# A change to a kernel

A Trainium2 kernel in raw Bass. Each change is traced through the code before it is run; then its result is given, and at the end why.

## The inputs

From the reference program:

~~~python
D_MODEL = 1024
BATCH = 1
SEQ = 128
DEPTH = 2
DEC_BATCH = 1
DEC_SEQ = 256
PAST_LEN = 128
GRID_W = 64
HEAD_DIM = 64
N_Q_HEADS = 8
N_KV_HEADS = 2
GROUP = N_Q_HEADS // N_KV_HEADS
ATT_W = N_Q_HEADS * HEAD_DIM
KV_W = N_KV_HEADS * HEAD_DIM
N_FREQ = HEAD_DIM // 4
ROPE_THETA = 10000.0
CONV_W = 512
POOL_W = 512
POOL_SIZES = (2, 4, 8, 16)
POOL_GROUPS = 4
POOL_GC = POOL_W // POOL_GROUPS
N_BRANCH = 4
BRANCH_W = 512
D_FF = -(-(8 * D_MODEL) // (3 * 256)) * 256
BLOCK = 128
WINDOW = 128
EPS = 1e-6
NEG = -1e30
kernel_name = "hybrid_diffusion_prefix_trunk_step"
_drawn_inputs = setup_inputs
def setup_inputs(seed: int = 0) -> dict:
    key = jax.random.key(seed)
    ks = jax.random.split(key, 32)
    n = lambda k, s, sc: jax.random.normal(k, s, jnp.float32) * sc
    n_in = 2 * ATT_W + 4 * KV_W + 3 * CONV_W + POOL_W + N_BRANCH * D_MODEL
    cshape = (DEC_BATCH, DEPTH, PAST_LEN, N_KV_HEADS, HEAD_DIM)
    return {
        'x_prompt': n(ks[0], (BATCH, SEQ, D_MODEL), 1.0),
        'x_sample': n(ks[1], (DEC_BATCH, DEC_SEQ, D_MODEL), 1.0),
        'cache_k_attn': n(ks[2], cshape, 1.0),
        'cache_v_attn': n(ks[3], cshape, 1.0),
        'cache_k_win': n(ks[4], cshape, 1.0),
        'cache_v_win': n(ks[5], cshape, 1.0),
        'c': n(ks[6], (DEC_BATCH, D_MODEL), 1.0),
        'c_ctx': n(ks[7], (D_MODEL,), 1.0),
        'w_mod': n(ks[8], (DEPTH, D_MODEL, 6 * D_MODEL), 0.5 * D_MODEL ** -0.5),
        'b_mod': n(ks[9], (DEPTH, 6 * D_MODEL), 0.01),
        'g_mix': 1.0 + n(ks[10], (DEPTH, D_MODEL), 0.02),
        'g_ffn': 1.0 + n(ks[11], (DEPTH, D_MODEL), 0.02),
        'w_in': n(ks[12], (DEPTH, D_MODEL, n_in), D_MODEL ** -0.5),
        'gq_attn': 1.0 + n(ks[13], (DEPTH, HEAD_DIM), 0.02),
        'gk_attn': 1.0 + n(ks[14], (DEPTH, HEAD_DIM), 0.02),
        'gq_win': 1.0 + n(ks[15], (DEPTH, HEAD_DIM), 0.02),
        'gk_win': 1.0 + n(ks[16], (DEPTH, HEAD_DIM), 0.02),
        'sink_win': n(ks[17], (DEPTH, N_Q_HEADS), 0.5),
        'conv_w': n(ks[18], (DEPTH, 3, CONV_W), 3 ** -0.5),
        'pool_w': n(ks[19], (DEPTH, POOL_GROUPS, POOL_GC, POOL_GC), POOL_GC ** -0.5),
        'pool_scale': 1.0 + n(ks[20], (DEPTH, POOL_W), 0.1),
        'w_branch': n(ks[21], (DEPTH, N_BRANCH, BRANCH_W, D_MODEL), BRANCH_W ** -0.5),
        'w_out': n(ks[22], (DEPTH, D_MODEL, D_MODEL), D_MODEL ** -0.5),
        'w_gate_up': n(ks[23], (DEPTH, D_MODEL, 2 * D_FF), D_MODEL ** -0.5),
        'w_down': n(ks[24], (DEPTH, D_FF, D_MODEL), D_FF ** -0.5),
    }
def setup_inputs(seed=0):
    import zlib
    import numpy as np
    out = dict(_drawn_inputs(seed))
    spreads = {}
    factors = {'cache_k_attn': 6.536,
     'cache_v_attn': 5.238,
     'cache_k_win': 5.266,
     'cache_v_win': 4.307,
     'b_mod': 3.164,
     'g_mix': 2.835,
     'g_ffn': 7.342,
     'gq_attn': 8.0,
     'gk_attn': 2.848,
     'gq_win': 8.0,
     'gk_win': 2.725,
     'sink_win': 8.0,
     'pool_scale': 2.87}
    for name, (base, spread) in spreads.items():
        noise = np.random.default_rng([zlib.crc32(name.encode()), seed]).standard_normal(out[name].shape)
        drawn = base * np.exp(spread * noise) if base else spread * noise
        out[name] = __import__('jax').numpy.asarray(drawn.astype(out[name].dtype))
    for name, factor in factors.items():
        out[name] = (out[name] * factor).astype(out[name].dtype)
    return out
~~~

## The kernel

This version passes the check below. Parts that the changes do not touch are left out, as marked.

~~~python
from contextlib import ExitStack
import numpy as np
import concourse.bass as bass
import concourse.mybir as mybir
P = 128
F32 = mybir.dt.float32
F32R = mybir.dt.float32r
ALU = mybir.AluOpType
ACT = mybir.ActivationFunctionType
AXX = mybir.AxisListType.X
DEPTH = 2
D = 1024
DC = D // P
T_LAT, T_CTX = 256, 128
T = T_LAT + T_CTX
# ... lines 16 to 37 left out
RING = 4
SLAB = 2048
LAT, CTX = slice(0, T_LAT), slice(T_LAT, T)
HALF_SWAP = [i ^ N_FREQ for i in range(32)]
V_BMOD, V_GMIX, V_GFFN, V_CONV, V_PSC, V_GAIN = 0, 48, 56, 64, 76, 80
NV = 84
NVX = NV + 4
M_SH1, M_SC1, M_G1, M_SH2, M_SC2, M_G2 = range(0, 48, 8)
# ... lines 46 to 74 left out
DOTS = 34
GATE_SLABS, GATE_DOTS = 5, 14
# ... lines 77 to 85 left out
def plan():
    units, slab_of = [], []
    def add(kind, indices, K, slab):
        slab_of.append(slab)
        for j, i in enumerate(indices):
            units.append(dict(kind=kind[j] if isinstance(kind, tuple) else kind, i=i, K=K,
                              part=j, slab=len(slab_of) - 1, shape=slab[0]))
# ... lines 93 to 122 left out
    U = len(units)
# ... lines 124 to 132 left out
    for i, at in reversed(list(enumerate((6, 7, 7, 7, 8, 9, 10, 11, 12, 13)))):
# ... lines 134 to 192 left out
        for at, what, y in ((F + 4 + 2 * x, "dot_", x), (F + 5 + 2 * x, "load_", x + 2)):
# ... lines 194 to 196 left out
        at = base["down"] + 1 + 2 * (x - 20)
# ... lines 198 to 206 left out
UNITS, SLABS, HOOKS, MID, BASE, LAST_UNIT, GATE_HOOKS = plan()
U, S = len(UNITS), len(SLABS)
# ... lines 209 to 236 left out
def columns(arrays):
    def cols(a):
        return a.reshape(DEPTH, -1, P)
    gains = [np.tile(arrays[n], (1, 2))[:, None, :] for n in ("gq_attn", "gk_attn", "gq_win", "gk_win")]
    swapped = [g[:, :, np.arange(P) ^ N_FREQ] for g in gains]
    v = np.concatenate([cols(arrays[n]) for n in ("b_mod", "g_mix", "g_ffn", "conv_w", "pool_scale")] + gains + swapped, axis=1)
# ... lines 243 to 248 left out
N_F, N_D = BASE["a"], BASE["down"]
assert U % RING == 0 and S % RING == 0
class Signal:
    def __init__(self, sem, per_layer, before=0, step=1):
        self.sem, self.per_layer, self.before, self.step = sem, per_layer, before, step
    def __call__(self, l, k):
        return self.sem, (l * self.per_layer + (k + self.before + 1)) * self.step
class Steps:
    def __init__(self, sem, sizes, name):
        self.sem, self.sizes, self.name = sem, sizes, name
# ... lines 259 to 271 left out
def program(nc, io, sizes):
    with ExitStack() as ctx:
        base = (nc.sbuf_base + 63) // 64 * 64
        top = base
        def place(name, shape, dt=F32, at=None):
            nonlocal top
            size = (2 if dt == mybir.dt.bfloat16 else 4) * int(np.prod(shape[1:]))
            size = (size + 31) // 32 * 32
            if at is None:
                at, top = top, top + size
            place.end = at + size
            return nc.alloc_sbuf_tensor_at(name, shape, dt, offset=at)
        raw = place("raw", [P, RING, SLAB])
        w_hi = place("w_hi", [P, RING, DC * P], F32R)
        w_lo = place("w_lo", [P, RING, DC * P], F32R)
# ... lines 287 to 292 stand in the diff
        br_hi = place("br_hi", [P, 16, T], F32R, at=G)
        br_lo = place("br_lo", [P, 16, T], F32R, at=G + 16 * T * 4)
        Z = G + 2 * 16 * T * 4
        merged = place("merged", [P, DC, T], at=Z)
        gate_t = place("gate_t", [P, 4, T], at=Z + DC * T * 4)
        assert place.end <= top
        Q1 = G + 8 * T * 4
        q_sq = place("q_sq", [P, 2, T], at=Q1)
        q_raw = place("q_raw", [P, 3, T], at=place.end)
        k_lo0 = place("k_lo0", [P, PAST + T], F32R, at=place.end)
        assert place.end - (PAST + T) * 4 >= Q1 + 4 * T * 4
        pw = place("pw", [P, CC, P], at=place.end)
        assert place.end <= Q1 + 8 * T * 4
        ZL = 1 + T_LAT + 1 + T_CTX + 1
        PL = 16 + T_LAT + 16 + T_CTX + 16
        pin = place("pin", [P, 2, PL], at=Z)
        ps_a = place("ps_a", [P, PL], at=place.end)
        ps_b = place("ps_b", [P, PL], at=place.end)
        cz = place("cz", [P, ZL], at=place.end)
        cy = place("cy", [P, 2, ZL - 1], at=place.end)
        cu = place("cu", [P, 2, T], at=place.end)
        cgb = place("cgb", [P, 2, T], at=place.end)
        assert place.end <= top, (place.end, top)
        nx = place("nx", [P, 4, T], at=Z)
        nf = place("nf", [P, 4, T], at=place.end)
        c_raw = place("c_raw", [2 * DC, P], at=G)
        cond_sg = place("cond_sg", [2 * DC, 2, P], at=place.end)
        start_w = place("start_w", [P, 4, SLAB], at=place.end)
        assert place.end <= Z
# ... lines 322 to 325 left out
        x_acc = place("x_acc", [P, T], at=place.end)
# ... lines 327 to 332 left out
        q_mix = place("q_mix", [P, 4, T], at=place.end)
        k_past = place("k_past", [P, 2, KVW], at=place.end)
        q_rot = place("q_rot", [P, T_LAT], at=place.end)
        k_out = place("k_out", [P, 2, KVW], at=place.end)
        assert place.end <= top
        mod_w = place("mod_w", [P, 2, SLAB], at=q_at + 3 * T * 4)
        next_row = place("next_row", [P, 2, 2 * P], at=place.end)
# ... lines 340 to 352 left out
        vec_all = place("vec_all", [P, DEPTH, NVX])
        vec = place("vec", [P, NVX])
        modc = place("modc", [P, 48, 2])
        gain = place("gain", [P, 2, DC, 2])
# ... lines 357 to 377 left out
        tr = psum("tr", [P, 2, 512])
        def signal(name, per_layer, before=0, step=1):
            return Signal(ctx.enter_context(nc.semaphore(name)), per_layer, before, step)
# ... lines 381 to 386 left out
        unit_done = signal("unit_done", U, before=RING)
        x_stat = signal("x_stat", 2)
        x_bcast = signal("x_bcast", 2)
# ... lines 390 to 402 left out
        hi_ready = signal("hi_ready", U)
        h_hi_ready = signal("h_hi_ready", 16)
# ... lines 405 to 424 left out
        ff_hi = signal("ff_hi", FC)
        cond_tanh = signal("cond_tanh", 0)
        lo_ready = signal("lo_ready", U, before=8)
        vec_ready = signal("vec_ready", 1)
# ... lines 429 to 434 stand in the diff
        k_ready = signal("k_ready", 2)
        past_split = signal("past_split", 2)
        qk_split = signal("qk_split", 10)
        v_ready = signal("v_ready", 2)
# ... lines 439 to 446 left out
        dot_both = signal("dot_both", 0, before=1)
        dot_ready = signal("dot_ready", DOTS // 2, before=1)
        cond_row_ready = signal("cond_row_ready", 0)
        gain_ready = signal("gain_ready", 5)
# ... lines 451 to 478 left out
        vals_in = signal("vals_in", 1, step=16 * 2)
# ... lines 480 to 500 left out
        def gate_dot(l, i):
            return (GATE_DOTS + DOTS) * l + i
        def own_dot(l, i):
            return gate_dot(l, GATE_DOTS) + (0 if l else OWN_FIRST) + i
        def next_dot(i):
            return GATE_DOTS + (i if i < OWN_FIRST else i + 8)
# ... lines 507 to 521 left out
        def load_mod(engine, w, l, at, done):
            rows = io["w_mod_pack"][l, at].rearrange("a p c -> p (a c)")
            for part in (slice(SLAB // 2, SLAB), slice(0, SLAB // 2)):
                engine.dma_start(w[:, part], rows[:, part]).then_inc(done, 16)
        def weights_of(n, to):
            u = UNITS[n]
            K, j, slot = u["K"], u["part"], u["slab"] % RING
# ... lines 529 to 533 left out
        def load_x(engine, s):
            part = slice(2 * s, 2 * s + 2)
            engine.dma_start(x[:, part, :].rearrange("p c t -> p (c t)"),
                             io["x_t"][:, part, :].rearrange("p c t -> p (c t)")).then_inc(x_in[s].sem, 16)
        @block.sync
        def _(sp):
            def slab(l, s, it=0, per=0):
                slot = s % RING
                layer = l % DEPTH if s < 2 and not isinstance(l, int) else l
                before, wrap = (s - RING) % S, U if s < RING else 0
                sp.wait_ge(*lo_ready(l, LAST_UNIT[before] - wrap + it * (2 * per)))
                dst, done = raw[:, slot, :], slab_in[slot].sem
# ... lines 546 to 548 left out
                for part in (slice(0, half), slice(half, 2 * half)):
                    sp.dma_start(dst[:, part], rows[:, part]).then_inc(done, 16)
# ... lines 551 to 596 left out
            for d in range(DC):
                sp.wait_ge(*x_ready(DEPTH - 1, 8 + d))
                sp.dma_start(io["y_t"][:, d, :], x[:, d, :]).then_inc(y_stored.sem, 16)
            sp.wait_ge(*kv_stored(DEPTH - 1, 0))
            sp.wait_ge(*y_stored(0, DC - 1))
        @block.tensor
        def _(pe):
            def parts(n, k):
                K = UNITS[n]["K"]
# ... lines 606 to 629 left out
            def unit(l, n, it=0, per=0):
                u = UNITS[n]
                pe.wait_ge(*lo_ready(l, n + it * per))
                first, last = u.get("first", True), u.get("last", True)
# ... lines 634 to 665 left out
            def normed_chunk(l, n, which, k):
                pe.wait_ge(*h_hi_ready(l, 8 * which + k))
# ... lines 668 to 673 left out
                pe.wait_ge(*h_ready(l, 8 * which + k))
# ... lines 675 to 679 left out
            def statistics(l, which):
                pe.wait_ge(*x_summed(l, 7 * which - 1))
                pe.wait_ge(*x_squared(l, 8 * which - 1))
                for t in range(TT):
                    part = slice(P * t, P * t + P)
# ... lines 685 to 691 left out
            def broadcast(l, which):
                pe.wait_ge(*x_rs_ready(l, which))
                for t in range(TT):
                    ins = pe.transpose(tr[:, 0, P * t:P * t + P], x_rs[:, t:t + 1].broadcast_to([P, P]), ident)
                ins.then_inc(x_bcast.sem, 1)
# ... lines 697 to 710 left out
            def hook(l, what, i, it):
# ... lines 712 to 744 left out
                elif what == "kout":
                    pe.wait_ge(*k_ready(l, i))
                    claim(0)
                    pe.transpose(tr[:, 0, 0:P], q_mix[:, i, CTX], ident).then_inc(k_turned.sem, 1)
                    reader[0] = k_out_ready(l, i)
                elif what == "cache":
                    pe.wait_ge(*past_in(l, 0))
                    claim(0)
                    pe.transpose(tr[:, 0, 0:P], k_past[:, i, :], ident).then_inc(past_turned.sem, 1)
# ... lines 754 to 813 left out
            def start_chunk(k, units=range(N_Q, N_Q + 3)):
                pe.wait_ge(*h_ready(0, k))
# ... lines 816 to 858 left out
            for l in range(DEPTH):
# ... lines 860 to 887 left out
                for k in range(DC):
                    normed_chunk(l, N_F, 1, k)
                unit(l, N_F + 3)
                with pe.Fori(0, 4) as it:
                    for n in range(N_F + 4, N_F + 12):
                        unit(l, n, it, 8)
                        after(l, n, it)
                for n in range(N_F + 36, N_D):
                    unit(l, n)
                    after(l, n)
                for n in range(N_D, U):
                    if n < N_D + 8 and n % 2 == 0:
                        pe.wait_ge(*ff_split(l, UNITS[n]["k0"] + UNITS[n]["K"] - 1))
                    unit(l, n)
                if l < DEPTH - 1:
# ... lines 903 to 910 left out
        def _(act):
# ... lines 912 to 918 left out
            def post(l, n, it=0, per=0):
# ... lines 920 to 922 left out
                if kind in ("out", "proj", "b", "gc"):
                    if kind == "b":
                        k = i + it * 4
                        act.wait_ge(*ff_prod(l, k))
                        c = bass.ds(k, 1) if per else slice(i, i + 1)
# ... lines 928 to 937 stand in the diff
                    if i >= 2:
                        act.wait_ge(*q_stat(l, i - 2))
                    act.activation(q_sq[:, i % 2, :], ps, ACT.Square)
                    if i >= 3:
# ... lines 942 to 949 left out
                elif kind == "pv":
# ... lines 951 to 954 left out
                    act.copy(pin[:, i % 2, 16:16 + T_LAT], ps[:, LAT])
                    act.copy(pin[:, i % 2, 32 + T_LAT:32 + T], ps[:, CTX]).then_inc(pool_in.sem, 1)
                elif kind == "gate":
# ... lines 958 to 963 left out
                    act.activation(gate_t[:, i % 4, :], ps, ACT.Tanh, scale=0.5).then_inc(gate_ready.sem, 1)
                elif kind == "a":
                    act.activation(ff_t[:, i % 2, :], ps, ACT.Tanh, scale=0.5).then_inc(ff_tanh.sem, 1)
# ... lines 967 to 969 left out
            def square(l, k):
                act.wait_ge(*x_ready(l, k))
                if k % 8 == 1:
                    act.wait_ge(*x_stat(l, k // 8))
# ... lines 974 to 979 stand in the diff
                        act.wait_ge(*attn_ready(l, NA - 1))
                    else:
                        act.wait_ge(*mod_sum(0, i - 1))
                    load_mod(act, gate_w[:, :], l, slice(8 + i, 9 + i), mod_in.sem)
                elif what == "cond_gate":
                    act.wait_ge(*attn_ready(l, NA - 1))
                    act.wait_ge(*kv_stored(l, 0))
                    act.dma_start(cond_all[:, :, :].rearrange("p c k -> p (c k)"),
                                  cond_row.rearrange("c k -> (c k)").unsqueeze(0).broadcast_to([P, 2 * D])).then_inc(cond_in.sem, 16)
                elif what == "load_gate":
                    if l or i >= 2:
                        act.wait_ge(*dot_both(0, gate_dot(l, i) - 2))
# ... lines 992 to 998 left out
                elif what == "load_next":
                    j = i + it * 4
                    act.wait_ge(*dot_both(0, next_dot(i) - 2 + it * 4))
                    load_chunk(act, mod_t[:, i % 2, :], (l + 1) % DEPTH, bass.ds(j, 1) if i < 6 else slice(i, i + 1),
# ... lines 1003 to 1009 left out
                elif what == "kout":
                    act.wait_ge(*k_turned(l, i))
                    act.copy(k_out[:, i, :], tr[:, 0, 0:P]).then_inc(k_out_ready.sem, 1)
                elif what == "cache":
                    act.wait_ge(*past_turned(l, i))
                    act.copy(k_hi[:, i, 0:PAST], tr[:, 0, 0:P]).then_inc(past_hi.sem, 1)
# ... lines 1016 to 1019 left out
                elif what == "scores":
# ... lines 1021 to 1025 left out
                    for n, c in enumerate(cs):
                        for g in range(2):
                            k, r = len(cs) * g + n, 2 * t + g
                            ins = act.activation(prob[:, i % 2, g, nk * n:nk * n + nk], sc[:, g, nk * n:nk * n + nk], ACT.Exp,
                                                 scale=q_rs[:, 2 + 4 * m + c, r:r + 1], bias=s_nm[i % 2][:, k:k + 1],
# ... lines 1031 to 1034 left out
                elif what == "probsT":
# ... lines 1036 to 1041 left out
                    act.copy(prob_t[:, i % 2, :, 0:nb, :], tr[:, :, 0:P * nb].rearrange("p g (b q) -> p g b q", b=nb))\
# ... lines 1043 to 1046 left out
                elif what == "conv":
                    act.wait_ge(*conv_ready(l, i))
                    act.copy(br_hi[:, i, LAT], cy[:, i % 2, 0:T_LAT])
                    act.copy(br_hi[:, i, CTX], cy[:, i % 2, T_LAT + 1:T + 1]).then_inc(conv_hi.sem, 1)
                elif what == "poolsplit":
                    act.wait_ge(*pooled(l, i))
                    n = BASE["pv"] + 8 * (i // 2) + i % 2
                    act.activation(br_hi[:, 4 + i, :], bank[:, (n + 1) % RING, 0:T], ACT.Identity,
# ... lines 1055 to 1068 stand in the diff
                    high(l, which, d)
                    if which == 0 and d == 4:
                        split(l, LOOKAHEAD)
            def slot(l, n, it=0, per=0):
                if n + LOOKAHEAD >= U:
                    if l < DEPTH - 1:
                        split(l + 1, n + LOOKAHEAD - U)
                elif n:
                    split(l, n + LOOKAHEAD, it, per)
                run_hooks(act, l, n, it, hook, ("cond_gate", "load_gate", "load", "mod", "load_next", "load_own"), MID[n])
                post(l, n, it, per)
            for s in range(2):
                load_x(act, s)
            act.dma_start(sink[:, :, :].rearrange("p l h -> p (l h)"),
                          io["sink_win"].rearrange("l h -> (l h)").unsqueeze(0).broadcast_to([P, DEPTH * NQ]))\
                .then_inc(sink_in.sem, 16)
            act.wait_ge(*cond_cols_in(0, 0))
            act.activation(cond_t[:, 0, :], cond_t[:, 1, :], ACT.Tanh, scale=0.5).then_inc(cond_tanh.sem, 1)
            act.wait_ge(*cond_rows_in(0, 1))
            act.activation(cond_sg[:, 0, :], c_raw[:, :], ACT.Tanh, scale=0.5).then_inc(cond_tanh.sem, 1)
# ... lines 1089 to 1096 left out
                if k >= 2:
                    act.wait_ge(*start_col(0, k - 2))
                act.copy(next_row[:, k % 2, :], start_bank[k % 4][:, 0:2 * P]).then_inc(start_row_ready.sem, 1)
            start_row(0)
# ... lines 1101 to 1122 stand in the diff
                    slot(l, n)
                for it in range(2):
                    for n in range(N_AC, N_AC + 16):
                        slot(l, n, it, 16)
                for d in range(4, DC):
                    merged_chunk(l, d)
                for n in range(N_O, N_F):
                    slot(l, n)
                norm(l, 1)
                for n in range(N_F, N_F + 4):
                    slot(l, n)
                with act.Fori(0, 4) as it:
                    for n in range(N_F + 4, N_F + 12):
                        slot(l, n, it, 8)
                for n in range(N_F + 36, U):
                    slot(l, n)
                if l < DEPTH - 1:
                    norm(l + 1, 0)
        @block.vector
        def _(dve):
            chain = Steps(dve_step, sizes, "dve")
            def split(l, n, it=0, per=0):
# ... lines 1145 to 1147 left out
                dve.tensor_tensor(to, src, hi.bitcast(F32), ALU.subtract).then_inc(lo_ready.sem, 1)
            def lo_part(to, x_, hi, scale=None):
                if scale is None:
                    return dve.tensor_tensor(to, x_, hi.bitcast(F32), ALU.subtract)
                return dve.scalar_tensor_tensor(to, x_, scale, hi.bitcast(F32), ALU.mult, ALU.subtract)
            def residual(l, n, k):
# ... lines 1154 to 1156 left out
                if k >= 8:
                    dve.wait_ge(*dot_ready(0, own_dot(l, k - 8) // 2))
                for c, part in enumerate((LAT, CTX)):
                    xs = x[:, k % 8, part]
                    ins = dve.scalar_tensor_tensor(xs, bank[:, b, part], modc[:, g, c:c + 1], xs, ALU.mult, ALU.add)
                ins.then_inc(x_ready.sem, 1)
            def before_split(l, n, it, per):
# ... lines 1164 to 1169 left out
                elif kind == "down" and u["last"]:
                    dve.wait_ge(*unit_done(l, n))
                    residual(l, n, 8 + i)
                elif kind == "b":
                    dve.wait_ge(*unit_done(l, n + it * per))
                    dve.wait_ge(*ff_made[i % 2])
                    dve.tensor_tensor(ff_f[:, i % 2, :], ff_s[:, i % 2, :], ps, ALU.mult).then_inc(ff_prod.sem, 1)
# ... lines 1177 to 1183 left out
                elif kind == "proj":
# ... lines 1185 to 1188 left out
                    if b == 0:
                        dve.scalar_tensor_tensor(merged[:, d, :], t, 1.0, ps, ALU.add, ALU.mult).then_inc(merge_begun.sem, 1)
                    else:
                        dve.scalar_tensor_tensor(t, t, 1.0, ps, ALU.add, ALU.mult).then_inc(merge_product.sem, 1)
# ... lines 1193 to 1231 left out
            def hook(l, what, i, it):
                if what == "sel":
                    dve.wait_ge(*mod_col(0, i))
                    c = slice(16 + 2 * i, 18 + 2 * i)
                    mod_columns(c, sc[:, i % 2, :], 1 + i % 2, vec[:, c], mod_added(0, i), mod_ready.sem)
                elif what in ("dot_gate", "dot_next", "dot_own"):
# ... lines 1238 to 1243 left out
                    if i % 2 == 0:
                        dve.wait_ge(*dot_ready(0, pair - 1))
                    dve.wait_ge(*dot_both(0, j - 1))
                    for c, (sem, value) in enumerate((dot_first(0, j), dot_both(0, j))):
# ... lines 1248 to 1251 left out
                    if i % 2:
# ... lines 1253 to 1261 left out
                        dve.scalar_tensor_tensor(modc[:, c, :], dot_sums[:, :, :], 0.5,
                                                 b.unsqueeze(2).broadcast_to([P, 2, 2]), ALU.mult, ALU.add)\
                            .then_inc(dot_ready.sem, 1)
# ... lines 1265 to 1267 left out
                elif what == "stat":
# ... lines 1269 to 1275 left out
                    if i < 2:
                        dve.tensor_scalar(q_ms[i % 2], ms, EPS, None, ALU.add).then_inc(q_ms_ready.sem, 1)
                    else:
                        dve.tensor_scalar(q_ms[i % 2], ms, EPS, SCALE ** -2, ALU.add, ALU.mult).then_inc(q_ms_ready.sem, 1)
# ... lines 1280 to 1290 left out
                    dve.tensor_tensor(mix[:, LAT], mix[:, LAT], q_rot[:, :], ALU.add).then_inc(q_mixed.sem, 1)
                elif what == "rnorm":
# ... lines 1293 to 1295 left out
                    dve.tensor_tensor(mix, mix, tr[:, 0, 0:T], ALU.mult).then_inc(k_ready.sem, 1)
                elif what == "cache":
                    dve.wait_ge(*past_hi(l, i))
                    lo_part(k_lo[i][:, 0:PAST], tr[:, 0, 0:P], k_hi[:, i, 0:PAST]).then_inc(past_split.sem, 1)
# ... lines 1300 to 1307 left out
                elif what == "scores":
# ... lines 1309 to 1323 left out
                    negated = dve.scalar_tensor_tensor(nm, s_max[:, 0:2 * n].rearrange("p (g c) -> p g c", g=2), -1.0, rs,
                                                       ALU.mult, ALU.mult)
                    if m == 0:
                        negated.then_inc(max_ready.sem, 1)
                    else:
# ... lines 1329 to 1332 left out
                        dve.tensor_tensor(s_sd[:, 0:2 * n].rearrange("p (g c) -> p g c", g=2), nm, two, ALU.subtract)\
                            .then_inc(max_ready.sem, 1)
                elif what == "scale":
# ... lines 1336 to 1339 left out
                    if m:
                        dve.wait_ge(*sink_exp(l, i - NA // 2))
                        s = chain.made(dve.tensor_tensor(total, total, s_se[:, 0:2 * n], ALU.add))
# ... lines 1343 to 1345 left out
                    for k in range(2 * n):
                        v = prob[:, i % 2, k // n, nk * (k % n):nk * (k % n) + nk]
                        ins = dve.tensor_scalar(v, v, s_r[:, k:k + 1], None, ALU.mult)
# ... lines 1349 to 1352 left out
                elif what == "conv":
                    dve.wait_ge(*conv_hi(l, i))
                    lo_part(br_lo[:, i, LAT], cy[:, i % 2, 0:T_LAT], br_hi[:, i, LAT])
                    lo_part(br_lo[:, i, CTX], cy[:, i % 2, T_LAT + 1:T + 1], br_hi[:, i, CTX]).then_inc(conv_split.sem, 1)
                elif what == "pooldiff":
# ... lines 1358 to 1360 left out
                    for at, m in ((16, T_LAT), (32 + T_LAT, T_CTX)):
                        ins = dve.scalar_tensor_tensor(p[:, at:at + m], src[:, at:at + m], 1.0 / w, p[:, at:at + m],
                                                       ALU.mult, ALU.subtract)
                    ins.then_inc(pool_ready.sem, 1)
                elif what == "poolsplit":
                    n = BASE["pv"] + 8 * (i // 2) + i % 2
                    dve.wait_ge(*pool_hi(l, i))
                    lo_part(br_lo[:, 4 + i, :], bank[:, (n + 1) % RING, 0:T], br_hi[:, 4 + i, :],
                            vec[:, V_PSC + i:V_PSC + i + 1]).then_inc(pool_split.sem, 1)
            def mean_square(l, which):
# ... lines 1371 to 1415 stand in the diff
                    before_split(l, n, it, per)
                if n + LOOKAHEAD >= U:
                    if l < DEPTH - 1:
                        split(l + 1, n + LOOKAHEAD - U)
                elif n:
                    split(l, n + LOOKAHEAD, it, per)
                run_hooks(dve, l, n, it, hook, ("sel", "dot_gate", "dot_next", "dot_own"), MID[n])
                if not first:
                    before_split(l, n, it, per)
                after_split(l, n, it, per)
# ... lines 1426 to 1428 left out
            dve.nop().then_inc(dot_ready.sem, 1)
            s = chain.made(dve.memset(cond[:, :, :], 0.0))
            dve.wait_ge(*cond_tanh(0, 0))
            s = chain.made(dve.scalar_tensor_tensor(cond_t[:, 0, :], cond_t[:, 0, :], 1.0, cond_t[:, 1, :], ALU.add, ALU.mult))
            dve.wait_ge(*s)
            for c in range(2):
                dve.tensor_scalar(cond[:, :, c], cond_t[:, 0, DC * c:DC * c + DC], 0.5, None, ALU.mult)\
                    .then_inc(cond_ready.sem, 1)
            dve.wait_ge(*cond_tanh(0, 1))
            dve.scalar_tensor_tensor(cond_sg[:, 1, :], cond_sg[:, 0, :], 1.0, c_raw[:, :], ALU.add, ALU.mult)\
                .then_inc(cond_row_ready.sem, 1)
            for k in range(1, DC):
                dve.wait_ge(*start_squared(0, k))
                if k == 1:
                    dve.tensor_tensor(x_acc[:, :], x_sq[:, 0, :], x_sq[:, 1, :], ALU.add).then_inc(start_added.sem, 1)
                else:
                    dve.wait_ge(*start_added(0, k - 2))
                    dve.tensor_tensor(x_acc[:, :], x_acc[:, :], x_sq[:, k % 2, :], ALU.add).then_inc(start_added.sem, 1)
            def vectors(l, at):
                dve.tensor_copy(vec[:, :], vec_all[:, bass.ds(at, 1), :].rearrange("p a v -> p (a v)"))\
                    .then_inc(vec_ready.sem, 1)
                dve.wait_ge(*vec_ready(l, 0))
            def sinks(at):
                s = chain.made(dve.tensor_scalar(nsink[:, :], sink[:, bass.ds(at, 1), :].rearrange("p a v -> p (a v)"),
                                                 -1.0, None, ALU.mult))
                dve.wait_ge(*s)
            def start_columns(k):
                g = start_group(k)
                dve.wait_ge(*start_col(0, k))
                mod_columns(slice(2 * g, 2 * g + 2), start_bank[k % 4], 2 + k % 4, vec_all[:, 0, 2 * g:2 * g + 2],
                            start_summed(0, k), start_ready.sem)
            mean_square(0, 0)
# ... lines 1461 to 1503 stand in the diff
            dve.wait_ge(*loaded_all(0, 0))
            for l in range(DEPTH):
                for n in range(0, N_AC):
                    slot(l, n)
                for it in range(2):
                    for n in range(N_AC, N_AC + 16):
# ... lines 1510 to 1515 stand in the diff
                norm(l, 1)
                for n in range(N_F, N_F + 4):
                    slot(l, n)
                with dve.Fori(0, 4) as it:
                    chain.enter("ffn", it)
# ... lines 1521 to 1527 stand in the diff
                    vectors(l + 1, (l + 1) % DEPTH)
                    sinks((l + 1) % DEPTH)
                    norm(l + 1, 0)
                    split(l + 1, LOOKAHEAD)
        @block.gpsimd
        def _(pool):
            chain = Steps(pool_step, sizes, "pool")
            def add_square(l, k):
# ... lines 1536 to 1538 left out
                if k % 8 == 1:
                    pool.tensor_tensor(x_acc[:, :], x_sq[:, 0, :], x_sq[:, 1, :], ALU.add).then_inc(x_summed.sem, 2)
                    return
                pool.wait_ge(*x_summed(l, k // 8 * 7 + k % 8 - 1))
                pool.tensor_tensor(x_acc[:, :], x_acc[:, :], x_sq[:, k % 2, :], ALU.add).then_inc(x_summed.sem, 1)
            def window(l, i):
# ... lines 1545 to 1548 left out
                s = chain.made(pool.tensor_tensor(ps_a[:, 1:PL], p[:, 0:PL - 1], p[:, 1:PL], ALU.add))
                src, dst, size, lo = ps_a, ps_b, 2, 1
                while size < w:
# ... lines 1552 to 1554 left out
                    s = chain.made(pool.tensor_tensor(dst[:, a:b], src[:, a - hf:b - hf], src[:, a + hf:b + hf], ALU.add))
# ... lines 1556 to 1558 left out
                for sq_, at, step in ((0, 16, T_LAT - 8), (1, 32 + T_LAT, T_CTX - 8)):
                    for e in range(2):
                        v = src[:, at + e * step:at + e * step + 8]
                        ins = pool.tensor_tensor(v, v, edge[:, 2 * sq_ + e, :], ALU.mult)
                ins.then_inc(window_sums.sem, 1)
            def merge(l, i, it):
# ... lines 1565 to 1570 left out
                pool.tensor_tensor(m, m, gate_t[:, d % 4, :], ALU.add).then_inc(merge_done.sem, 1)
            def rms(l, which):
                pool.wait_ge(*x_ms_ready(l, which))
                pool.tensor_tensor(x_rs, x_ms, exponent[:, 0:1].broadcast_to([P, TT]), ALU.pow).then_inc(x_rs_ready.sem, 1)
            pool.memset(h_lo[:, 6:8, :].bitcast(F32), 0.0).then_inc(zeros_ready.sem, 1)
            pool.wait_ge(*chain.made(pool.memset(exponent[:, :], -0.5)))
            rms(0, 0)
# ... lines 1578 to 1584 stand in the diff
                for m, name in enumerate(("attn", "win")):
                    pool.dma_start(vals[:, m, 0, :], io["cache_v_" + name][0, l].rearrange("t h c -> t (h c)"))\
                        .then_inc(vals_in.sem, 16)
                pool.dma_start(pw[:, :, :], io["pool_w"][l].rearrange("g c e -> c g e")).then_inc(pw_in.sem, 16)
                for i in range(10):
                    pool.wait_ge(*q_ms_ready(l, i))
                    pool.tensor_tensor(q_rs[:, i, :], q_ms[i % 2], exponent[:, 0:1].broadcast_to([P, 2 * TT]), ALU.pow)\
# ... lines 1592 to 1607 left out
                with pool.If(l < DEPTH - 1):
                    rms(l + 1, 0)
                chain.leave(DEPTH)
SHAPES_OUT = {
    "y_t": (P, DC, T),
    "k_attn": (1, DEPTH, T_CTX, NKV, HD), "v_attn": (1, DEPTH, T_CTX, NKV, HD),
    "k_win": (1, DEPTH, T_CTX, NKV, HD), "v_win": (1, DEPTH, T_CTX, NKV, HD),
# ... lines 1615 to 1621 left out
def kernel(**inputs):
# ... lines 1623 to 1628 left out
    arrays["w_mod_t"] = np.ascontiguousarray(arrays["w_mod"].transpose(0, 2, 1)).reshape(DEPTH, 48, P, D)
# ... lines 1630 to 1639 left out
~~~

## The check

Each version is built for the chip and then run in the instruction-level simulator with its race detector on. The run must end, and the outputs must be finite and agree with the reference within bounds. A version can fail by a data race, a semaphore race, a deadlock, NaN or inf, wrong values, a read of memory that it has not written, or a refusal by the build. The simulator fills memory that was never written with NaN and refuses most reads of bytes that still belong to an earlier tile.

## Change 1, to the kernel above

~~~diff
--- before.py
+++ after.py
@@ -287,6 +287,7 @@
         x = place("x", [P, DC, T])
         h_hi = place("h_hi", [P, DC, T], F32R)
         h_lo = place("h_lo", [P, DC, T], F32R)
+        xg = place("xg", [P, DC, T], at=place.end - DC * T * 4)
         G = top
         f_hi = place("f_hi", [P, FC, T], F32R)
         f_lo = place("f_lo", [P, FC, T], F32R)
@@ -429,6 +430,7 @@
         x_ms_ready = signal("x_ms_ready", 2)
         start_added = signal("start_added", 0)
         x_normed = signal("x_normed", 16)
+        x_gained = signal("x_gained", 16, before=-8)
         h_ready = signal("h_ready", 16)
         q_ms_ready = signal("q_ms_ready", 10)
         q_mixed = signal("q_mixed", 10)
@@ -928,10 +930,12 @@
                         act.mul(f_hi[:, c, :].rearrange("p a t -> p (a t)"), ff_f[:, i % 2, :], 0.5).then_inc(ff_hi.sem, 1)
                     if kind == "out":
                         square(l, i)
+                        gained(l, 1, i)
                     return
                 if kind == "down":
-                    if u["last"]:
+                    if u["last"] and l < DEPTH - 1:
                         square(l, 8 + i)
+                        gained(l + 1, 0, i)
                     return
                 act.wait_ge(*unit_done(l, n + it * per))
                 if kind == "norm":
@@ -974,6 +978,12 @@
                 elif l or k:
                     act.wait_ge(*x_summed(l, (k - 2) // 8 * 7 + (k - 2) % 8))
                 act.activation(x_sq[:, k % 2, :], x[:, k % 8, :], ACT.Square).then_inc(x_squared.sem, 1)
+            def gained(l, which, d):
+                if d == 0:
+                    act.wait_ge(*gain_ready(l, 4 if which else 3))
+                for c, part in enumerate((LAT, CTX)):
+                    ins = act.activation(xg[:, d, part], x[:, d, part], ACT.Identity, scale=gain[:, which, d, c:c + 1])
+                ins.then_inc(x_gained.sem, 1)
             def hook(l, what, i, it):
                 if what == "load":
                     if i == 0:
@@ -1055,14 +1065,17 @@
                                    scale=vec[:, V_PSC + i:V_PSC + i + 1]).then_inc(pool_hi.sem, 1)
             def high(l, which, d):
                 shift = (M_SH1, M_SH2)[which]
-                if which == 0 and d % 2 == 0:
-                    act.wait_ge(*gain_ready(l, d // 2))
-                elif d == 0:
-                    act.wait_ge(*gain_ready(l, 4))
                 act.wait_ge(*x_normed(l, 8 * which + d))
                 for c, part in enumerate((LAT, CTX)):
+                    ins = act.activation(h_hi[:, d, part], nx[:, d % 4, part], ACT.Identity, bias=modc[:, shift + d, c:c + 1])
+                ins.then_inc(h_hi_ready.sem, 1)
+            def start_high(d):
+                if d % 2 == 0:
+                    act.wait_ge(*gain_ready(0, d // 2))
+                act.wait_ge(*x_normed(0, d))
+                for c, part in enumerate((LAT, CTX)):
                     ins = act.activation(h_hi[:, d, part], nx[:, d % 4, part], ACT.Identity,
-                                         scale=gain[:, which, d, c:c + 1], bias=modc[:, shift + d, c:c + 1])
+                                         scale=gain[:, 0, d, c:c + 1], bias=modc[:, M_SH1 + d, c:c + 1])
                 ins.then_inc(h_hi_ready.sem, 1)
             def norm(l, which):
                 for d in range(DC):
@@ -1101,22 +1114,22 @@
             split(0, 0)
             split(0, 1)
             start_row(1)
-            high(0, 0, 0)
-            high(0, 0, 1)
+            start_high(0)
+            start_high(1)
             split(0, 2)
             start_row(2)
             start_row(3)
-            high(0, 0, 2)
+            start_high(2)
             start_row(4)
-            high(0, 0, 3)
+            start_high(3)
             start_row(5)
-            high(0, 0, 4)
+            start_high(4)
             start_row(6)
             start_row(7)
-            high(0, 0, 5)
-            high(0, 0, 6)
+            start_high(5)
+            start_high(6)
             split(0, LOOKAHEAD)
-            high(0, 0, 7)
+            start_high(7)
             act.wait_ge(*cond_stored(0, 0))
             for l in range(DEPTH):
                 for n in range(0, N_AC):
@@ -1371,45 +1384,55 @@
                 dve.wait_ge(*x_stat(l, which))
                 dve.tensor_scalar(x_ms, tr[:, 0, 0:TT], EPS, None, ALU.add).then_inc(x_ms_ready.sem, 1)
             full = {}
-            def gains(l, which, d, n, columns_in, k):
-                sc_, g_ = (M_SC1, M_SC2)[which], (V_GMIX, V_GFFN)[which]
-                dve.wait_ge(*columns_in)
-                dve.scalar_tensor_tensor(gain[:, which, d:d + n, :], modc[:, sc_ + d:sc_ + d + n, :], 1.0,
-                                         vec[:, g_ + d:g_ + d + n].unsqueeze(2).broadcast_to([P, n, 2]),
+            def start_gains(d, k):
+                dve.wait_ge(*start_ready(0, d + 1))
+                dve.scalar_tensor_tensor(gain[:, 0, d:d + 2, :], modc[:, M_SC1 + d:M_SC1 + d + 2, :], 1.0,
+                                         vec[:, V_GMIX + d:V_GMIX + d + 2].unsqueeze(2).broadcast_to([P, 2, 2]),
                                          ALU.add, ALU.mult).then_inc(gain_ready.sem, 1)
-                dve.wait_ge(*gain_ready(l, k))
-            def normed(l, which, d):
+                dve.wait_ge(*gain_ready(0, k))
+            def start_normed(d):
                 if d >= 4:
-                    dve.wait_ge(*h_hi_ready(l, 8 * which + d - 4))
+                    dve.wait_ge(*h_hi_ready(0, d - 4))
                 dve.tensor_tensor(nx[:, d % 4, :], x[:, d, :], tr[:, 0, 0:T], ALU.mult).then_inc(x_normed.sem, 1)
-            def whole(l, which, d):
-                shift = (M_SH1, M_SH2)[which]
-                dve.wait_ge(*x_normed(l, 8 * which + d))
+            def start_whole(d):
+                dve.wait_ge(*x_normed(0, d))
                 for c, part in enumerate((LAT, CTX)):
-                    ins = dve.tensor_scalar(nf[:, d % 4, part], nx[:, d % 4, part], gain[:, which, d, c:c + 1],
-                                            modc[:, shift + d, c:c + 1], ALU.mult, ALU.add)
+                    ins = dve.tensor_scalar(nf[:, d % 4, part], nx[:, d % 4, part], gain[:, 0, d, c:c + 1],
+                                            modc[:, M_SH1 + d, c:c + 1], ALU.mult, ALU.add)
                 full[d] = chain.made(ins)
-            def low(l, which, d):
+            def start_low(d):
                 dve.wait_ge(*full[d])
-                dve.wait_ge(*h_hi_ready(l, 8 * which + d))
+                dve.wait_ge(*h_hi_ready(0, d))
                 lo_part(h_lo[:, d, :], nf[:, d % 4, :], h_hi[:, d, :]).then_inc(h_ready.sem, 1)
-            def norm(l, which):
+            def gains(l, which):
                 if which:
                     dve.wait_ge(*mod_ready(0, GATE_SLABS - 1))
-                    gains(l, 1, 0, DC, dot_ready(0, gate_dot(l, GATE_DOTS - 1) // 2), 4)
-                for d in range(DC + 1):
-                    if which == 0 and d % 2 == 0 and d < DC:
-                        if d:
-                            low(l, 0, d - 1)
-                        gains(l, 0, d, 2, dot_ready(0, (GATE_DOTS + DOTS) // 2 - 1), d // 2)
-                    if d == 0:
-                        dve.wait_ge(*x_bcast(l, which))
+                    dve.wait_ge(*dot_ready(0, gate_dot(l, GATE_DOTS - 1) // 2))
+                else:
+                    dve.wait_ge(*dot_ready(0, next_dot(15) // 2))
+                sc_, g_ = (M_SC1, M_SC2)[which], (V_GMIX, V_GFFN)[which]
+                dve.scalar_tensor_tensor(gain[:, which, :, :], modc[:, sc_:sc_ + DC, :], 1.0,
+                                         vec_all[:, l, g_:g_ + DC].unsqueeze(2).broadcast_to([P, DC, 2]),
+                                         ALU.add, ALU.mult).then_inc(gain_ready.sem, 1 if which else 4)
+            def normed(l, which, d):
+                dve.wait_ge(*x_gained(l, 8 * which + d))
+                if d >= 4:
+                    dve.wait_ge(*h_ready(l, 8 * which + d - 4))
+                dve.tensor_tensor(nx[:, d % 4, :], xg[:, d, :], tr[:, 0, 0:T], ALU.mult).then_inc(x_normed.sem, 1)
+            def low(l, which, d):
+                shift = (M_SH1, M_SH2)[which]
+                dve.wait_ge(*h_hi_ready(l, 8 * which + d))
+                for c, part in enumerate((LAT, CTX)):
+                    ins = dve.scalar_tensor_tensor(h_lo[:, d, part], nx[:, d % 4, part], modc[:, shift + d, c:c + 1],
+                                                   h_hi[:, d, part].bitcast(F32), ALU.add, ALU.subtract)
+                ins.then_inc(h_ready.sem, 1)
+            def norm(l, which):
+                dve.wait_ge(*x_bcast(l, which))
+                for d in range(DC + 2):
                     if d < DC:
                         normed(l, which, d)
-                    if d and (which or d % 2 or d == DC):
-                        low(l, which, d - 1)
-                    if d < DC:
-                        whole(l, which, d)
+                    if d >= 2:
+                        low(l, which, d - 2)
             def slot(l, n, it=0, per=0):
                 first = UNITS[n]["kind"] == "down" or (UNITS[n]["kind"] == "out" and n != N_O)
                 if first:
@@ -1461,43 +1484,43 @@
             dve.wait_ge(*vectors_in(0, 0))
             vectors(0, 0)
             dve.wait_ge(*x_bcast(0, 0))
-            normed(0, 0, 0)
+            start_normed(0)
             start_columns(0)
-            normed(0, 0, 1)
+            start_normed(1)
             split(0, 0)
             split(0, 1)
             start_columns(1)
-            gains(0, 0, 0, 2, start_ready(0, 1), 0)
-            whole(0, 0, 0)
-            low(0, 0, 0)
-            whole(0, 0, 1)
-            low(0, 0, 1)
+            start_gains(0, 0)
+            start_whole(0)
+            start_low(0)
+            start_whole(1)
+            start_low(1)
             split(0, 2)
             for d in range(2, 6):
-                normed(0, 0, d)
+                start_normed(d)
             start_columns(2)
             start_columns(3)
-            gains(0, 0, 2, 2, start_ready(0, 3), 1)
-            whole(0, 0, 2)
-            low(0, 0, 2)
-            whole(0, 0, 3)
-            low(0, 0, 3)
-            normed(0, 0, 6)
-            normed(0, 0, 7)
+            start_gains(2, 1)
+            start_whole(2)
+            start_low(2)
+            start_whole(3)
+            start_low(3)
+            start_normed(6)
+            start_normed(7)
             start_columns(4)
             start_columns(5)
-            gains(0, 0, 4, 2, start_ready(0, 5), 2)
-            whole(0, 0, 4)
-            low(0, 0, 4)
-            whole(0, 0, 5)
+            start_gains(4, 2)
+            start_whole(4)
+            start_low(4)
+            start_whole(5)
             start_columns(6)
             start_columns(7)
-            gains(0, 0, 6, 2, start_ready(0, 7), 3)
-            low(0, 0, 5)
-            whole(0, 0, 6)
-            low(0, 0, 6)
-            whole(0, 0, 7)
-            low(0, 0, 7)
+            start_gains(6, 3)
+            start_low(5)
+            start_whole(6)
+            start_low(6)
+            start_whole(7)
+            start_low(7)
             split(0, LOOKAHEAD)
             dve.wait_ge(*sink_in(0, 0))
             sinks(0)
@@ -1510,6 +1533,7 @@
                         slot(l, n, it, 16)
                 for d in range(4, DC):
                     merged_chunk(l, d)
+                gains(l, 1)
                 for n in range(N_O, N_F):
                     slot(l, n)
                 mean_square(l, 1)
@@ -1521,7 +1545,11 @@
                     for n in range(N_F + 4, N_F + 12):
                         slot(l, n, it, 8)
                     chain.leave(4)
-                for n in range(N_F + 36, U):
+                for n in range(N_F + 36, N_D):
+                    slot(l, n)
+                if l < DEPTH - 1:
+                    gains(l + 1, 0)
+                for n in range(N_D, U):
                     slot(l, n)
                 if l < DEPTH - 1:
                     mean_square(l + 1, 0)
@@ -1578,7 +1606,7 @@
             pool.wait_ge(*loaded_all(0, 0))
             with pool.Fori(0, DEPTH) as l:
                 chain.enter("layer", l)
-                pool.wait_ge(*gain_ready(l, 3))
+                pool.wait_ge(*x_normed(l, 7))
                 for m, name in enumerate(("attn", "win")):
                     pool.dma_start(k_past[:, m, :], io["cache_k_" + name][0, l].rearrange("t h c -> t (h c)"))\
                         .then_inc(past_in.sem, 16)
~~~

### Trace

1. The hunks, in order.
 - Line 287: `xg` [P, DC, T] F32 at `place.end - DC * T * 4`. `h_lo` takes 8·384·4 = 12288 bytes, so `xg` lies exactly on `h_lo`, and `top` does not move.
 - Line 429: semaphore `x_gained`, 16 per layer, before=-8.
 - ACT `post`: "out" adds `gained(l, 1, i)`. "down" calls `square` and `gained(l + 1, 0, i)` only under `l < DEPTH - 1`.
 - ACT: new `gained`; `high` loses its gain scale and its gain waits; `start_high` keeps the old form for layer 0, and the prologue calls it.
 - DVE: `start_*` copies of the old helpers; new `gains`, `normed`, `low`, `norm`; `whole` goes from the steady path.
 - DVE layer loop: `gains(l, 1)` before the out units and `gains(l + 1, 0)` before the down units.
 - Pool: the layer-top wait moves from `gain_ready(l, 3)` to `x_normed(l, 7)`.

2. Does writing `xg[d]` destroy an `h_lo` chunk still being read? `square(l, i)` first executes `act.wait_ge(*x_ready(l, k))`, and `x_ready` comes from `residual`, behind the unit's completion. On TensorE, the Trainium skill says that matmuls start and complete in program order. The normed-input units come before "out", and the a and b units come before "down". The left-out merged split cannot sit in `h_lo`: its first four chunks appear to be made inside the AC loop, while gate units still read h; the exact buffer is on left-out lines. On the printed lines the overlay is ordered.

3. Within a norm, `normed` reads `xg[d]`, and `low` later writes `h_lo[d]`, the same bytes. `low` waits `h_hi_ready(l, 8 * which + d)`, ACT's `high` waits `x_normed` for d, and `x_normed` follows the read. The alias is closed by that chain. As for the `nx` slots, at d=4 `normed` waits `h_ready` of chunk 0. Trip 2 ran `low` 0 and trip 3 ran `low` 1, so the increment lies earlier in program order. At d=7 it waits for chunk 3, done in trip 5. Trips 8 and 9 finish `low` 6 and 7. No cycle.

4. Values of `x_gained`: layer 0 which=1 waits 0·16 + 8 + d - 8 + 1 = 1..8, and ACT gives 8. Layer 1 which=0 waits 9..16, given by layer 0's down units. Layer 1 which=1 waits 17..24, from the out units. They match.

5. Values of `gain_ready`, 5 per layer: four `start_gains` give 4, `gains(0, 1)` gives 5 = `gain_ready(0, 4)`, `gains(1, 0)` adds 4 to reach 9 = `gain_ready(1, 3)`, and `gains(1, 1)` gives 10. ACT waits for them at d=0. The counts agree.

6. Operands: `scale=gain[:, which, d, c:c + 1]` and `bias=modc[...]` are fp32 [P, 1] operands, which ACTIVATE takes. `low` has two SBUF streams and one pointer scalar, all from partition 0. `normed` has one PSUM input, `tr`, within the limit of one. The algebra holds: (x·gain)·rs + shift, and the low part is the same sum minus `h_hi`.

7. Do the moved `gains` wait on DVE's own later hooks? `gains(l + 1, 0)` needs pair `next_dot(15) // 2`. The printed plan line puts `dot_` x at F + 4 + 2x, so x=15 is at F+34, before F+36. The positions of the gate dots for `gains(l, 1)` are on left-out lines, so that stays undecided. Pool's `x_normed(l, 7)` wants 16l + 8: 8 from `start_normed`, then 24 after layer 1's first norm. Reachable.

8. The guard on "down" removes `square(1, 8..15)`, and with it eight increments of `x_squared` in the last layer. Who depends on them? Pool runs `add_square(l, k)`, which reads `x_sq` and increments `x_summed`; its call sites and the head of the function are left out. Was the second half run by Pool in layer 1 at all? The passing ACT code settles that. `square(1, 10)` waited `x_summed(l, (k - 2) // 8 * 7 + (k - 2) % 8)`, which is `x_summed(1, 7)`.

9. The counting of `x_summed`: `statistics` waits index 7·which - 1 plus the last `x_squared`, so Pool adds k = 1..6 of each half: 2 + 5 = 7, or 14 per layer. `x_summed(1, 7)` is therefore 14 + 8 = 22. Layer 0 gives 14 and layer 1's first half gives 7, total 21. The 22nd increment can only come from Pool's `add_square(1, 9)`, which adds 2. Had Pool skipped it, the version before would have hung on ACT. So Pool does run second-half adds in layer 1.

10. Does the change take them out of Pool? Its only hunk there is the layer-top wait. The printed `with pool.If(l < DEPTH - 1):` guards just `rms(l + 1, 0)`, and the adds are elsewhere. Hence Pool in layer 1 still reaches `add_square(1, 9)`.

11. What does that call wait for? Its visible body reads `x_sq[:, 0, :]` and `x_sq[:, 1, :]`, written by ACT under `x_squared`; the wait itself is in the left-out head. A cross-engine read needs a semaphore, and `square`'s activation is the printed increment of `x_squared`. With 16 per layer, the count ends at 16 + 8 = 24 after layer 1's out units, while k=9 needs 16 + 9 + 1 = 26. No later increment exists, because `l < DEPTH - 1` is false at l=1.

12. Could the outputs still finish? SP waits `x_ready(DEPTH - 1, 8 + d)`, which DVE provides without Pool, so `y_t` may be stored. Pool would still stay at its wait and never reach `chain.leave(DEPTH)`, so the run does not end.

13. Ranking: the aliasing, the `nx` reuse and the counts of the new semaphores close. The starved Pool wait in layer 1's second half holds on every schedule. It rests on one unseen wait line, but the old ACT wait proves the call, and the cross-engine data demand the wait. The forecast is a hang.

Verdict before the run: it deadlocks (chance of passing: 6 in 100).

### Result

The version failed with a data race.

~~~text
RaceCondition: Single-core race (core 0)
WRITE(vals_82) without proper synchronization with prior op READ(mod_w_90) which is PE instruction #133, but this WRITE is only synchronized with PE instructions through #125. The current op is SDMA packets on SWDGE queue 0 (qPoolDynamic) engines 0,1,2,3,4,5,6,7,8,9,10,11,12,13,14,15 (#2 on engine 0).
Prior Instruction I-1296 :  PE Matmult out=[dt.float32@tr_set+98816:[[1024, 32], [1, 256]]] in=[dt.float32@mod_w_90_set+2816:[[4096, 128], [1, 256]], dt.float32@cond_100_set+96:[[256, 128], [1, 32]]] start_tensor_calc=True stop_tensor_calc=False tile_size=(128, 32) tile_position=(0, 96) 
Current Instruction I-14934 :  PL DMACopy out=[dt.float32@vals_82_set:[[1024, 128], [1, 128]], R64[Pool_bcreg0_lo:Pool_bcreg0_hi]] in=[dt.float32@in_cache_v_attn_set:R[Pool_tmp_14930][[128, 128], [1, 128]], R64[Pool_bcreg0_lo:Pool_bcreg0_hi]] queue=qPoolDynamic mode=Copy oob_is_err=True cce_op=AluOpType.bypass single_packet=False ant_dge_precooked=False  update:S[vals_in]+=16
~~~

## Trying a fix

Pool's DMA into `vals` may begin once PE #125 is known finished, while PE #133 still reads `mod_w` on the same bytes. Layer 0's `x_normed(l, 7)` wants 8, which `start_normed(7)` supplies before `start_columns(4)` to `start_columns(7)`. The old `gain_ready(l, 3)` wanted 4, supplied by `start_gains(6, 3)` behind `start_columns(7)` and its `start_col(0, 7)` wait. Replacing that wait set off the race. Step 7 checked only reachability. Both waits are needed: layer 1's gain increments now come before its norm, so `x_normed` must stay. Steps 8 to 11 found a second fault, hidden here: the guard removes squares that Pool's adds likely await; the wait itself is left out. Only `gained` needs that guard.

~~~diff
--- before.py
+++ after.py
@@ -934,7 +934,8 @@
                     return
                 if kind == "down":
-                    if u["last"] and l < DEPTH - 1:
+                    if u["last"]:
                         square(l, 8 + i)
-                        gained(l + 1, 0, i)
+                        if l < DEPTH - 1:
+                            gained(l + 1, 0, i)
                     return
                 act.wait_ge(*unit_done(l, n + it * per))
@@ -1607,4 +1608,5 @@
             with pool.Fori(0, DEPTH) as l:
                 chain.enter("layer", l)
+                pool.wait_ge(*gain_ready(l, 3))
                 pool.wait_ge(*x_normed(l, 7))
                 for m, name in enumerate(("attn", "win")):
~~~

Pool now waits for 4 and 8 in layer 0, and for 9 and 24 in layer 1. DVE alone makes both counts, in order, so later increments cannot race. Restoring the last squares brings `x_squared` to 32 and feeds `add_square(1, 9)`. No space total changes. The remaining risks are unseen: where the merged split lies relative to `h_lo`, and whether the gate dots come before `gains(l, 1)`. Passing is more likely than not. Chance of passing: 80 in 100.

The patched version passed the check.

The run confirms that the version passes, though it was not run on a chip. The added wait cures the race by restoring layer 0's order; in layer 1 it adds none. The change keeps its `x_normed` wait. "Both waits are needed" is too strong: `start_low(7)` follows both increments, and so does `low(1, 0, 7)`, so one wait for `h_ready(l, 7)` would order as much. No run tested the restored `square` calls alone.

## Why change 1 failed

The rule, from the message: a write must be ordered after an earlier read of the same bytes. Before the change, the wait for `start_col(0, 7)` inside `start_columns(7)`, ahead of the fourth `gains` call, protected `mod_w`. The increment of `start_col` is on left-out lines; the message and the passing patch bear this out.

A chip could be harmed too: the Trainium skill, in its architecture overview, calls unsynchronised access to the same memory a real hazard, and the late matmul could take cache values as weights.

The trace in hindsight. Step 7 fell short, though its counts are right. It asked of the Pool wait only whether its count is met: "8 from `start_normed`, then 24 after layer 1's first norm. Reachable." It never listed what `gain_ready(l, 3)` had held back. `mod_w` is placed by `at=q_at + 3 * T * 4` over existing space, and Pool's next lines are DMAs, so the shortened order was a thing to check.

Steps 8 to 12 name a second fault that is likely real: the last layer loses its second-half `square` calls, while Pool's adds are inferred to remain. No run shows the hang; the race was reported first. The patched version does not have it, because `square(l, 8 + i)` runs again for both layers and only `gained` is guarded. Step 13's ranking was wrong in putting that hang first.

To carry over. When a wait ahead of writes is moved to another signal, place both signals in their producers' program order and list the accesses to the written bytes whose completion only the replaced signal implied.
